# Row gather for the early experts: skipping unused rows by bounds check, with masked combine weights

A Trainium2 kernel in raw Bass, reviewed for correctness before it was run.

## The reference

~~~python
import jax, jax.numpy as jnp
from jax import lax
import numpy as np
D_MODEL = 1024
BATCH = 1
SEQ = 128
DEPTH = 1
DEC_BATCH = 1
DEC_SEQ = 256
PAST_LEN = 128
GRID_W = 64
D_MIX = D_MODEL
D_RNN = D_MIX // 2
D_FOURIER = D_MIX - D_RNN
RNN_HEADS = 8
RNN_HEAD_DIM = D_RNN // RNN_HEADS
CONV_W = 4
CONV_LEFT = 2
RG_C = 8.0
FOURIER_GROUPS = 4
FOURIER_GROUP_DIM = D_FOURIER // FOURIER_GROUPS
D_IN = 2 * D_RNN + D_FOURIER
N_GROUPS = 4
EXPERTS_PER_GROUP = 4
N_EXPERTS = N_GROUPS * EXPERTS_PER_GROUP
TOP_K = 2
D_EXPERT = D_MODEL // 2
ALPHA = (2.0 * DEPTH) ** 0.25
BETA = (8.0 * DEPTH) ** -0.25
LN_EPS = 1e-5
N_MOD = 6
kernel_name = "hybrid_rglru_fnet_hmoe_flow_step"
def layer_norm(x, g, b):
    xf = x.astype(jnp.float32)
    mu = jnp.mean(xf, axis=-1, keepdims=True)
    var = jnp.mean(jnp.square(xf - mu), axis=-1, keepdims=True)
    y = (xf - mu) * lax.rsqrt(var + LN_EPS)
    return (y * g.astype(jnp.float32) + b.astype(jnp.float32)).astype(x.dtype)
def pos_embed_2d(n, d, dtype):
    rows = n // GRID_W
    r = jnp.repeat(jnp.arange(rows, dtype=jnp.float32), GRID_W)
    col = jnp.tile(jnp.arange(GRID_W, dtype=jnp.float32), rows)
    q = d // 4
    freqs = 1.0 / (10000.0 ** (jnp.arange(q, dtype=jnp.float32) / q))
    ar = r[:, None] * freqs[None]
    ac = col[:, None] * freqs[None]
    emb = jnp.concatenate([jnp.sin(ar), jnp.cos(ar), jnp.sin(ac), jnp.cos(ac)], axis=-1)
    return emb.astype(dtype)
def centred_conv(x, w, b):
    n = x.shape[1]
    xp = jnp.pad(x, ((0, 0), (CONV_LEFT, CONV_W - 1 - CONV_LEFT), (0, 0)))
    out = xp[:, 0:n] * w[0]
    for k in range(1, CONV_W):
        out = out + xp[:, k:k + n] * w[k]
    return out + b
def block_diag(x, w, b):
    bsz, n, _ = x.shape
    xh = x.reshape(bsz, n, RNN_HEADS, RNN_HEAD_DIM)
    y = jnp.einsum('bnhi,hij->bnhj', xh, w).reshape(bsz, n, D_RNN)
    return y + b
def _lin_combine(left, right):
    a1, b1 = left
    a2, b2 = right
    return a1 * a2, a2 * b1 + b2
def rglru_scan(x, wa, ba, wi, bi, lam, h0, reverse):
    xf = x.astype(jnp.float32)
    r = jax.nn.sigmoid(block_diag(x, wa, ba).astype(jnp.float32))
    i = jax.nn.sigmoid(block_diag(x, wi, bi).astype(jnp.float32))
    log_a = -RG_C * r * jax.nn.softplus(-lam.astype(jnp.float32))
    a = jnp.exp(log_a)
    mult = jnp.sqrt(-jnp.expm1(2.0 * log_a))
    bt = mult * i * xf
    h0f = h0.astype(jnp.float32)
    if reverse:
        bt = bt.at[:, -1].add(a[:, -1] * h0f)
    else:
        bt = bt.at[:, 0].add(a[:, 0] * h0f)
    _, h = lax.associative_scan(_lin_combine, (a, bt), axis=1, reverse=reverse)
    final = h[:, 0] if reverse else h[:, -1]
    return h.astype(x.dtype), final.astype(x.dtype)
def rglru_bidir(x, wa, ba, wi, bi, lam, h0):
    hf, sf = rglru_scan(x, wa[0], ba[0], wi[0], bi[0], lam[0], h0[:, 0], False)
    hb, sb = rglru_scan(x, wa[1], ba[1], wi[1], bi[1], lam[1], h0[:, 1], True)
    return hf + hb, jnp.stack([sf, sb], axis=1)
def fourier_mix(x, w, b):
    bsz, n, _ = x.shape
    xg = x.reshape(bsz, n, FOURIER_GROUPS, FOURIER_GROUP_DIM).astype(jnp.float32)
    f = jnp.fft.fft2(xg, axes=(1, 3), norm='ortho').real.astype(x.dtype)
    y = jnp.einsum('bngi,gij->bngj', f, w).reshape(bsz, n, D_FOURIER)
    return y + b
def hier_moe(h, wg, bg, we, be, w_gate, w_up, w_down):
    bsz, n, d = h.shape
    t = h.reshape(bsz * n, d)
    ntok = t.shape[0]
    pg = jax.nn.softmax((t @ wg + bg).astype(jnp.float32), axis=-1)
    g = jnp.argmax(pg, axis=-1)
    p_top = jnp.take_along_axis(pg, g[:, None], axis=-1)
    le = (t @ we + be).astype(jnp.float32).reshape(ntok, N_GROUPS, EXPERTS_PER_GROUP)
    le_g = jnp.take_along_axis(le, g[:, None, None], axis=1)[:, 0]
    pe = jax.nn.softmax(le_g, axis=-1)
    v, idx = lax.top_k(pe, TOP_K)
    v = v / jnp.sum(v, axis=-1, keepdims=True)
    w_k = p_top * v
    eidx = g[:, None] * EXPERTS_PER_GROUP + idx
    comb = jnp.sum(jax.nn.one_hot(eidx, N_EXPERTS, dtype=jnp.float32) * w_k[..., None], axis=1)
    hg = jnp.einsum('td,edf->tef', t, w_gate)
    hu = jnp.einsum('td,edf->tef', t, w_up)
    hid = jax.nn.silu(hg) * hu * comb[..., None].astype(t.dtype)
    out = jnp.einsum('tef,efd->td', hid, w_down)
    return out.reshape(bsz, n, d)
def trunk_layer(x, mod, h0, p):
    sh1, sc1, g1, sh2, sc2, g2 = [mod[:, k, None, :] for k in range(N_MOD)]
    h = x * (1.0 + sc1) + sh1
    u = h @ p['w_in']
    xr = u[..., :D_RNN]
    gr = u[..., D_RNN:2 * D_RNN]
    xf = u[..., 2 * D_RNN:]
    xr = centred_conv(xr, p['conv_w'], p['conv_b'])
    yr, states = rglru_bidir(xr, p['rg_wa'], p['rg_ba'], p['rg_wi'], p['rg_bi'], p['rg_lam'], h0)
    yr = yr * jax.nn.gelu(gr)
    yf = fourier_mix(xf, p['fn_w'], p['fn_b'])
    mix = jnp.concatenate([yr, yf], axis=-1) @ p['w_out']
    x = layer_norm(ALPHA * x + g1 * mix, p['ln1_g'], p['ln1_b'])
    h2 = x * (1.0 + sc2) + sh2
    y2 = hier_moe(h2, p['router_g_w'], p['router_g_b'], p['router_e_w'], p['router_e_b'],
                  p['ex_w_gate'], p['ex_w_up'], p['ex_w_down'])
    x = layer_norm(ALPHA * x + g2 * y2, p['ln2_g'], p['ln2_b'])
    return x, states
def setup_inputs(seed: int = 0) -> dict:
    key = jax.random.key(seed)
    ks = jax.random.split(key, 40)
    f32 = jnp.float32
    def nrm(k, shape, s):
        return jax.random.normal(k, shape, f32) * s
    lam_u = jax.random.uniform(ks[13], (DEPTH, 2, D_RNN), f32, 0.9, 0.999)
    return {
        'x_prompt': nrm(ks[0], (BATCH, SEQ, D_MODEL), 1.0),
        'x_sample': nrm(ks[1], (DEC_BATCH, DEC_SEQ, D_MODEL), 1.0),
        'state_rglru': nrm(ks[2], (DEC_BATCH, DEPTH, 2, D_RNN), 0.5),
        'c': nrm(ks[3], (DEC_BATCH, D_MODEL), 1.0),
        'c_ctx': nrm(ks[4], (D_MODEL,), 1.0),
        'ln_in_g': 1.0 + nrm(ks[5], (D_MODEL,), 0.02),
        'ln_in_b': nrm(ks[6], (D_MODEL,), 0.02),
        'w_ada': nrm(ks[7], (DEPTH, D_MODEL, N_MOD * D_MODEL), 0.5 * D_MODEL ** -0.5),
        'b_ada': nrm(ks[8], (DEPTH, N_MOD * D_MODEL), 0.02),
        'w_in': nrm(ks[9], (DEPTH, D_MODEL, D_IN), D_MODEL ** -0.5),
        'conv_w': nrm(ks[10], (DEPTH, CONV_W, D_RNN), CONV_W ** -0.5),
        'conv_b': nrm(ks[11], (DEPTH, D_RNN), 0.02),
        'rg_wa': nrm(ks[12], (DEPTH, 2, RNN_HEADS, RNN_HEAD_DIM, RNN_HEAD_DIM), RNN_HEAD_DIM ** -0.5),
        'rg_ba': nrm(ks[14], (DEPTH, 2, D_RNN), 0.02),
        'rg_wi': nrm(ks[15], (DEPTH, 2, RNN_HEADS, RNN_HEAD_DIM, RNN_HEAD_DIM), RNN_HEAD_DIM ** -0.5),
        'rg_bi': nrm(ks[16], (DEPTH, 2, D_RNN), 0.02),
        'rg_lam': jnp.log(lam_u) - jnp.log1p(-lam_u),
        'fn_w': nrm(ks[17], (DEPTH, FOURIER_GROUPS, FOURIER_GROUP_DIM, FOURIER_GROUP_DIM), FOURIER_GROUP_DIM ** -0.5),
        'fn_b': nrm(ks[18], (DEPTH, D_FOURIER), 0.02),
        'w_out': nrm(ks[19], (DEPTH, D_MIX, D_MODEL), BETA * D_MIX ** -0.5),
        'ln1_g': 1.0 + nrm(ks[20], (DEPTH, D_MODEL), 0.02),
        'ln1_b': nrm(ks[21], (DEPTH, D_MODEL), 0.02),
        'router_g_w': nrm(ks[22], (DEPTH, D_MODEL, N_GROUPS), D_MODEL ** -0.5),
        'router_g_b': nrm(ks[23], (DEPTH, N_GROUPS), 0.01),
        'router_e_w': nrm(ks[24], (DEPTH, D_MODEL, N_EXPERTS), D_MODEL ** -0.5),
        'router_e_b': nrm(ks[25], (DEPTH, N_EXPERTS), 0.01),
        'ex_w_gate': nrm(ks[26], (DEPTH, N_EXPERTS, D_MODEL, D_EXPERT), D_MODEL ** -0.5),
        'ex_w_up': nrm(ks[27], (DEPTH, N_EXPERTS, D_MODEL, D_EXPERT), D_MODEL ** -0.5),
        'ex_w_down': nrm(ks[28], (DEPTH, N_EXPERTS, D_EXPERT, D_MODEL), BETA * D_EXPERT ** -0.5),
        'ln2_g': 1.0 + nrm(ks[29], (DEPTH, D_MODEL), 0.02),
        'ln2_b': nrm(ks[30], (DEPTH, D_MODEL), 0.02),
    }
def reference(x_prompt, x_sample, state_rglru, c, c_ctx, ln_in_g, ln_in_b, w_ada, b_ada, w_in,
              conv_w, conv_b, rg_wa, rg_ba, rg_wi, rg_bi, rg_lam, fn_w, fn_b, w_out, ln1_g, ln1_b,
              router_g_w, router_g_b, router_e_w, router_e_b, ex_w_gate, ex_w_up, ex_w_down,
              ln2_g, ln2_b):
    n_lat = x_sample.shape[1]
    xp = layer_norm(x_prompt, ln_in_g, ln_in_b)
    xs = layer_norm(x_sample + pos_embed_2d(n_lat, D_MODEL, x_sample.dtype)[None], ln_in_g, ln_in_b)
    silu_c = jax.nn.silu(c)
    silu_ctx = jax.nn.silu(c_ctx)[None]
    new_states = []
    for l in range(DEPTH):
        p = {
            'w_in': w_in[l], 'conv_w': conv_w[l], 'conv_b': conv_b[l],
            'rg_wa': rg_wa[l], 'rg_ba': rg_ba[l], 'rg_wi': rg_wi[l], 'rg_bi': rg_bi[l], 'rg_lam': rg_lam[l],
            'fn_w': fn_w[l], 'fn_b': fn_b[l], 'w_out': w_out[l], 'ln1_g': ln1_g[l], 'ln1_b': ln1_b[l],
            'router_g_w': router_g_w[l], 'router_g_b': router_g_b[l],
            'router_e_w': router_e_w[l], 'router_e_b': router_e_b[l],
            'ex_w_gate': ex_w_gate[l], 'ex_w_up': ex_w_up[l], 'ex_w_down': ex_w_down[l],
            'ln2_g': ln2_g[l], 'ln2_b': ln2_b[l],
        }
        mod_ctx = (silu_ctx @ w_ada[l] + b_ada[l]).reshape(1, N_MOD, D_MODEL)
        mod_lat = (silu_c @ w_ada[l] + b_ada[l]).reshape(-1, N_MOD, D_MODEL)
        h0_ctx = jnp.zeros((xp.shape[0], 2, D_RNN), xp.dtype)
        xp, st_ctx = trunk_layer(xp, mod_ctx, h0_ctx, p)
        new_states.append(st_ctx)
        xs, _ = trunk_layer(xs, mod_lat, state_rglru[:, l], p)
    new_state_rglru = jnp.stack(new_states, axis=1)
    return (xp, xs, new_state_rglru)
_drawn_inputs = setup_inputs
def setup_inputs(seed=0):
    import zlib
    import numpy as np
    out = dict(_drawn_inputs(seed))
    spreads = {}
    factors = {'state_rglru': 6.233,
     'rg_ba': 8.0,
     'rg_bi': 6.576,
     'fn_b': 25.2,
     'ln1_g': 2.905,
     'ln1_b': 2.694,
     'router_g_b': 21.77,
     'router_e_b': 41.8,
     'ln2_g': 8.628,
     'ln2_b': 8.138}
    for name, (base, spread) in spreads.items():
        noise = np.random.default_rng([zlib.crc32(name.encode()), seed]).standard_normal(out[name].shape)
        drawn = base * np.exp(spread * noise) if base else spread * noise
        out[name] = __import__('jax').numpy.asarray(drawn.astype(out[name].dtype))
    for name, factor in factors.items():
        out[name] = (out[name] * factor).astype(out[name].dtype)
    return out
~~~

## The kernel before

This version passed the check below.

Parts that the change does not touch are left out, as marked.

~~~python
from contextlib import ExitStack
import numpy as np
import concourse.bass as bass
from concourse import mybir
F32 = mybir.dt.float32
F32R = mybir.dt.float32r
BF16 = mybir.dt.bfloat16
I32 = mybir.dt.int32
ALU = mybir.AluOpType
ACT = mybir.ActivationFunctionType
AX = mybir.AxisListType
P = 128
D = 1024
KD = D // P
SEQ = 128
LAT = 256
TOK = SEQ + LAT
NT = TOK // P
DR = D // 2
CR = DR // P
FG = 4
NE = 16
NG = 4
EPG = NE // NG
FE = D // 2
KF = FE // P
GRID_W = 64
ALPHA = 2.0 ** 0.25
LN_EPS = 1e-5
W = SEQ + 3 + LAT + 1
TC = [0, SEQ + 3, SEQ + 3 + P]
SEG = [(0, SEQ), (SEQ + 3, LAT)]
SEGC = [(0, SEQ), (SEQ, LAT)]
XW = W + 3
UNIT = 4096
RING = 6
SLOTS = 7
NP1 = 17
HALF = P // 2
CAP = P
PASSES = TOK // CAP
NSLOT = 2 * TOK
HS = NSLOT // 2
XCOL = NSLOT + CAP
NU = 3 * NE
LAST = NE - 1
G2_AT = NE - 3
BY_ROWS = 7
EMPTY = NSLOT + CAP
C_ID = 0
C_COD16 = 128
C_COD4 = C_COD16 + 16
C_SUM = C_COD4 + 4
C_ROW = C_SUM + NG + NE
C_SEG = C_ROW + 4
C_IOTA = C_SEG + 3 * NE
NCONST = C_IOTA + NSLOT
F_CH, F_CTX, F_LAT = 0, 256, 512
F_TRI = F_LAT + 2 * 512
NDFT = F_TRI + 2 * P
A_C, A_CTX, A_BADA, A_LNG, A_LNB, A_CW, A_CB, A_L1G, A_L1B, NA = 0, 8, 16, 64, 72, 80, 96, 100, 108, 116
B_BA, B_BI, B_LAM, B_ST, B_FB, NB = 0, 8, 16, 24, 32, 36
SH1, SC1, G1, SH2, SC2, G2 = range(6)
def constants():
# ... lines 65 to 90 left out
    k = np.arange(GRID_W, dtype=np.float32)[:, None] * freqs[None]
    pos = np.concatenate([np.sin(k), np.cos(k)], axis=-1).astype(np.float32)
    return c, f, pos
def build(nc, t):
    ctx = ExitStack()
    with ctx:
        def sem(name):
            return ctx.enter_context(nc.semaphore(name))
# ... lines 99 to 101 left out
        RB = UNIT * 4
# ... lines 103 to 106 left out
        place = [o]
        def keep(name, shape, dt=F32):
            n = int(np.prod(shape[1:])) * (2 if dt == BF16 else 4)
            n = (n + 31) // 32 * 32
            place[0] += n
            return at(name, place[0] - n, shape, dt)
        cst0 = place[0]
        cst = keep("cst", [P, NCONST])
        tri_ones = keep("tri_ones", [P, 2, P], BF16)
        marks16 = keep("marks16", [P, NT, NE], BF16)
        before16 = keep("before16", [P, NT, NE], BF16)
        strow = at("strow", place[0], [P, P])
        mrow = keep("mrow", [P, 512])
        cond32 = keep("cond32", [P, KD, 38])
        mod0 = place[0]
        modT = keep("modT", [P, 6 * KD, 2])
        cols = keep("cols", [P, NA + NB])
        cond = keep("cond", [P, KD, 2])
        cmod = keep("cmod", [P, 2, KD, 2])
        bga = keep("bga", [P, 16])
        slotd = at("slotd", place[0], [P, 2, NT])
        ab = at("ab", place[0] + 32, [P, 2])
        spl = keep("spl", [P, 6, 8])
        stat = keep("stat", [P, NT, 16])
        selq = keep("selq", [P, 4], F32R)
        stin = keep("stin", [P, 16])
        small = keep("small", [P, 8])
        pw = keep("pw", [P, 2, NT])
        wk = keep("wk", [P, 2, NT])
        comb = keep("comb", [P, NT, NE])
        totoff = keep("totoff", [P, 2, NE])
        io = keep("io", [P, 1 + PASSES, NE])
        cnt = keep("cnt", [P, 1 + NE + PASSES * NE], I32)
        rowid = keep("rowid", [P, 2, NT], I32)
        wr = keep("wr", [P, KD, 32])
        rb = keep("rb", [P, NG + NE])
        lg = keep("lg", [P, NT, NG + NE])
        router0 = place[0]
        rt = keep("rt", [P, 8, NT, NE])
        oh5 = at("oh5", router0, [P, NT, NG + NE])
        mark5 = at("mark5", router0 + 256, [P, NT, NG + NE])
        top5 = at("top5", router0 + 512, [P, 2, NT, 5])
        stq = at("stq", place[0], [P, 24])
        rs = keep("rs", [P, 12, NT])
        seltmp = at("seltmp", router0, [P, TOK])
        A0 = place[0]
        bg1 = at("bg1", A0 + 10240, [P, D])
        g1p = at("g1p", A0 + 14336, [P, 2, 512], F32R)
        lgT = at("lgT", A0, [P, TOK])
        tmp2 = at("tmp2", A0 + 10240, [P, 2, D])
        h2T = at("h2T", A0 + 18432, [P, KD, TOK])
        h2H = at("h2H", A0 + 30720, [P, NT, D], F32R)
        h2L = at("h2L", A0 + 43008, [P, NT, D], F32R)
        B0 = A0 + 39296
        rows0 = A0 + 55680
        end = rows0 + 8 * D * 4
        assert end <= base + nc.sbuf_bytes_remaining
        sel = at("sel", A0, [P, NT, NSLOT], F32R)
        Prow = at("Prow", A0 + 9216, [P, 2, TOK])
        selA = at("selA", A0 + 26624, [P, 2, HS])
        xTa = at("xTa", A0 + 12288, [P, KD // 2, XCOL])
        xTb = at("xTb", rows0, [P, KD // 2, XCOL])
# ... lines 169 to 173 left out
        selT = [at("selT0", A0 + 40960, [P, TOK], F32R), at("selT1", A0 + 70016, [P, TOK], F32R)]
        y12 = at("y12", A0 + 43008, [P, NT, D])
        yh = at("yh", A0, [P, D], F32R)
        yl = at("yl", A0 + 4096, [P, D], F32R)
        part = [at("part0", A0, [P, D]), at("part1", A0 + 4096, [P, D])]
        stage0 = cst0 + (C_IOTA + P + 7) // 8 * 8 * 4
        stage = at("stage", stage0, [P, D])
        selt = at("selt", stage0 + D * 4, [P, NT, P])
        assert stage0 + (D + NT * P) * 4 <= mod0
# ... lines 183 to 195 left out
        Z = at("Z", o, [P, 2, NT, 2 * P]); o += 2 * NT * 2 * P * 4
# ... lines 197 to 214 left out
        PS = ctx.enter_context(nc.psum_tensor("PS", [P, 8, 512], F32))
        s = {n: sem(n) for n in (
            "const_in iota_in rowA_in rowB_in lnin_in wbd_in smallw_in ln1_in ln2_in rtr_in cols_ps "
            "cols_sb cond_done zeroed ln_xhat xT_ps xT_sb mrow_sb modT_ps mod_sb h_done win_ps win_sb "
            "conv_done gate_ps gate_act rec_v mult_done q_done ta_done sq_done scan_done gelu_t gelu_th "
            "gelu_done yr_done mixed_ps mixed_sb z_ps z_sb f_ps yf_sb g1p_done row_ps row_sb mix_ps x1n "
# ... lines 221 to 241 left out
        slot_rows = nc.dram_tensor("slot_rows", (EMPTY + 16, D), F32).ap()
# ... lines 243 to 251 left out
        WIN_UNIT = [2, 5, 6]
        CONSUMED = [0, 1, 3, 4, 2, 7, 8, 5, 9, 10, 6, 13, 14, 11, 15, 16, 12]
        ISSUED = [0, 1, 2, 3, 4, 5, 6, 7, 9, 10, 8, 13, 14, 11, 15, 16, 12]
        WOUT_UNIT = [11, 15]
        PIECES = [[(0, 0, 512), (1, 512, 512)], [(2, 0, 512), (3, 512, 512)], [(4, 0, 512), (5, 512, 256), (1, 768, 256)]]
        def consumed(u):
            return CONSUMED.index(u) + 1
        GATE_WITHIN = {5: 1, 6: 3, 7: 4, 8: 6}
        GATE_AFTER = {4: 0, 5: 2, 7: 5, 8: 7}
        ADA = [(SH1, 0), (SC1, 0), (SH1, 1), (SC1, 1), (G1, 0), (G1, 1), (SH2, 0), (SH2, 1), (SC2, 0), (SC2, 1),
               (G2, 0), (G2, 1)]
        ADA_UNIT = [0, 1, 3, 4, 7, 8, 9, 10, 13, 14, 16, 12]
        GA, GB, GG1, GD, GE = range(5)
        MEMBERS = [(0, 1), (2, 3), (4, 5), (6, 7, 8, 9), (10, 11)]
        SUM_BANK = [6, 6, 6, 5, 1]
        COL_PS = [(7, 0), (7, 16), None, (4, 0), (0, 0)]
        COL_COUNT = {GA: 1, GB: 2, GD: 3, GE: 4}
# ... lines 269 to 279 left out
        BACK = [2, 6, 2]
# ... lines 281 to 311 left out
        REST = [(0, 1), (5, 6), (3, 4)]
# ... lines 313 to 331 left out
        def _(sp):
# ... lines 333 to 357 left out
            for v, e, j in [order[v] for v in (2, 3, RING, 0, 4, 5, 1)] + order[SLOTS:]:
# ... lines 359 to 367 left out
                if v == 1:
                    sp.dma_start(slot_rows[:, :], t["empty"].partition_broadcast(EMPTY + 16)).then_inc(s["empty_in"], 16)
            sp.wait_ge(s["unit_used"], NU - SLOTS + 1)
            for r, n in enumerate(("ln2_g", "ln2_b")):
# ... lines 372 to 374 left out
            def again(k, pb, e):
                sp.wait_ge(s["ov_acc"], k * NT + 1)
                for j in range(3):
                    w = experts[j][:, bass.ds(e, 1)]
                    sp.dma_start(expert_view(ring[j], j),
                                 w.rearrange("p a h c n -> p (a h) c n" if j == 2 else "p a k n -> p (a k) n"))\
                        .then_inc(s["ov_in"], 16)
            overflow(sp, most, again)
            for i in range(NT):
                dst = t["y_prompt"][0] if i == 0 else t["y_sample"][0, (i - 1) * P:i * P]
                for n, (c0, w_) in enumerate(((0, D),) if i < NT - 1 else ((0, 512), (512, 512))):
                    sp.wait_ge(s["fin_done"], i + n + 1)
                    sp.dma_start(dst[:, c0:c0 + w_], y12[:, i, c0:c0 + w_]).then_inc(s["out_done"], 16)
            sp.wait_ge(s["out_done"], 16 * (NT + 1))
        @block.scalar
        def _(act):
# ... lines 391 to 410 left out
            def ada_rows(g):
# ... lines 412 to 414 left out
                elif g:
                    act.wait_ge(s["modT_ps"], {GB: 1, GG1: 2, GE: 3}[g])
                act.copy(mrow[:, :], PS[:, SUM_BANK[g], :]).then_inc(s["mrow_sb"], 1)
            def x_cols(i):
# ... lines 419 to 588 left out
            def x_in(e):
# ... lines 590 to 598 left out
                def few():
                    act.copy(dst[:, 0:KD // 2, 0:HALF], xTa[:, :, bass.ds(off, HALF)])
                    act.copy(dst[:, KD // 2:, 0:HALF], xTb[:, :, bass.ds(off, HALF)]).then_inc(s["xs_ready"], 1)
                def many():
                    act.copy(dst[:, 0:KD // 2, :], xTa[:, :, bass.ds(off, CAP)])
                    act.copy(dst[:, KD // 2:, :], xTb[:, :, bass.ds(off, CAP)]).then_inc(s["xs_ready"], 1)
                fork(act, n, few, many)
            def gate_tanh(e):
# ... lines 607 to 658 left out
            def again(k, pb, e):
                off = act.value_load(cnt[0:1, bass.ds(pb * NE + e + 1 + NE, 1)], min_val=0, max_val=NSLOT)
                act.wait_ge(s["ov_acc"], k * NT + 1)
                act.copy(xs[0][:, 0:KD // 2, :], xTa[:, :, bass.ds(off, CAP)])
                act.copy(xs[0][:, KD // 2:, :], xTb[:, :, bass.ds(off, CAP)]).then_inc(s["ov_xs"], 1)
                act.wait_ge(s["ov_g"], k + 1)
                act.activation(sg[:, :], PS[:, 0, :], ACT.Tanh, scale=0.5).then_inc(s["ov_sg"], 1)
# ... lines 666 to 673 left out
        def _(dve):
            n_step = [0]
            n_norm = [0]
            def step(ins):
                n_step[0] += 1
                ins.then_inc(s["dve_step"], 1)
# ... lines 680 to 703 left out
            for i in range(NT):
                dve.wait_ge(x_in[i], 16)
                if i > 0:
                    x = xn[:, i, :]
                    dve.wait_ge(pos_in[0], 32)
                    dve.wait_ge(pos_in[i], 32)
                    step(dve.tensor_tensor(x[:, D // 2:], x[:, D // 2:], pos[:, 0, :], ALU.add))
                    link(dve.tensor_tensor(x[:, 0:D // 2], x[:, 0:D // 2], pos[:, i, :], ALU.add))
                norm_var(xn[:, i, :], stat[:, i, :])
# ... lines 713 to 737 left out
            def mod_out(g):
# ... lines 739 to 744 left out
                sub = c0 - base
                dve.wait_ge(s["modT_ps"], COL_COUNT[g])
                link(dve.tensor_tensor(
                    modT[:, base:base + gap * n_m, :].rearrange("p (m b) t -> p m b t", b=gap)[:, :, sub:sub + 4, :],
# ... lines 749 to 786 left out
            for b in range(2):
# ... lines 788 to 797 left out
                for it in range(4 * b, 4 * b + 4):
                    c, d = it // 2, it % 2
                    for n, (c0, m) in enumerate(SEG):
# ... lines 801 to 805 left out
                        if n == 0:
                            step(sc_)
                    sc_.then_inc(s["scan_done"], 1)
                    dve.wait_ge(s["scan_done"], it + 1)
# ... lines 810 to 817 left out
            dve.wait_ge(s["mrow_sb"], GG1 + 1)
            step(dve.tensor_copy(selq[:, :], cst[:, C_SUM:C_SUM + 4]))
            link(dve.tensor_copy(g1p[:, 0, :], mrow[:, :]))
            dve.tensor_tensor(g1p[:, 1, :], mrow[:, :], g1p[:, 0, :].bitcast(F32), ALU.subtract).then_inc(s["g1p_done"], 1)
            dve.wait_ge(s["lnin_in"], 32)
            for i in range(NT):
                link(dve.tensor_tensor(xn[:, i, :], xn[:, i, :], lnin[:, 0, :], ALU.mult))
                step(dve.tensor_tensor(xn[:, i, :], xn[:, i, :], lnin[:, 1, :], ALU.add))
            dve.wait_ge(s["dve_step"], n_step[0])
            dve.wait_ge(s["p1_used"], consumed(WIN_UNIT[2]))
            for c in range(CR):
                dve.wait_ge(s["gelu_done"], c + 1)
                for (c0, m), (k0, _) in zip(SEG, SEGC):
                    step(dve.scalar_tensor_tensor(out=mixT[:, c, k0:k0 + m], in0=xc[:, c, c0:c0 + m],
                                                  scalar=0.5, in1=gr[:, c, c0:c0 + m], op0=ALU.mult, op1=ALU.mult))
                dve.wait_ge(s["dve_step"], n_step[0])
                dve.nop().then_inc(s["yr_done"], 1)
            dve.wait_ge(s["bg1_in"], 16)
            for q in range(2):
                dve.wait_ge(s["row_ps"], q + 1)
                b0 = 2 + 4 * q
                step(dve.tensor_tensor(rows[:, q, :], PS[:, b0:b0 + 2, :].rearrange("p a n -> p (a n)"), bg1[:, :], ALU.add))
                dve.wait_ge(s["dve_step"], n_step[0])
                dve.nop().then_inc(s["row_sb"], 1)
# ... lines 842 to 914 left out
            og, first = oh5[:, :, 0:NG], oh5[:, :, NG:]
            oh1, oh2, pair, asg = rt[:, 4], rt[:, 5], rt[:, 6], marks16[:, :, :]
            mx2, top = rs[:, 0:4, :].rearrange("p a i -> p i a"), rs[:, 4:8, :].rearrange("p a i -> p i a")
            link(dve.scalar_tensor_tensor(out=rt[:, 7], in0=first, scalar=-2e30, in1=el, op0=ALU.mult, op1=ALU.add))
            first_max(by_group(rt[:, 7]), C_COD4, by_group(oh2), mx2, by_group(rt[:, 4]), top)
            og4 = og.unsqueeze(3).broadcast_to([P, NT, NG, EPG])
            link(dve.tensor_tensor(pair, first, oh2, ALU.add))
            dve.tensor_tensor(by_group(asg), by_group(pair), og4, ALU.mult).then_inc(s["assign_done"], 1)
            link(dve.tensor_tensor(by_group(pair), by_group(pair), og4, ALU.mult))
            link(dve.tensor_tensor_scan(rt[:, 7].rearrange("p i e -> p (i e)"), cst[:, C_SEG:C_SEG + NT * NE],
                                        pair.rearrange("p i e -> p (i e)"), 0.0, ALU.mult, ALU.add))
            dve.tensor_tensor(before16[:, :, :], rt[:, 7], pair, ALU.subtract).then_inc(s["assign_done"], 1)
            step(dve.tensor_tensor(by_group(oh1), by_group(first), og4, ALU.mult))
            step(dve.tensor_tensor(by_group(oh2), by_group(oh2), og4, ALU.mult))
            low_part(1)
            dve.wait_ge(s["rank_ps"], 1)
            place_ps = PS[:, 0, 0:NT * NE].rearrange("p (i e) -> p i e", e=NE)
            dve.wait_ge(s["dve_step"], n_step[0])
            step(dve.tensor_tensor(rt[:, 7], place_ps, oh1, ALU.mult))
            step(dve.tensor_tensor(rt[:, 6], place_ps, oh2, ALU.mult))
            step(dve.tensor_copy(totoff[:, :, :], PS[:, 0, NT * NE:(NT + 2) * NE].rearrange("p (a e) -> p a e", e=NE)))
            dve.wait_ge(s["dve_step"], n_step[0] - 1)
            step(dve.tensor_reduce(pw[:, 0, :], rt[:, 7], AX.X, ALU.add))
            step(dve.tensor_reduce(pw[:, 1, :], rt[:, 6], AX.X, ALU.add))
            dve.wait_ge(s["dve_step"], n_step[0])
            dve.nop().then_inc(s["pw_done"], 1)
            def pick(m):
                h, i = m // NT, m % NT
                need(dve, "sel_done", m - 1)
                dve.tensor_scalar(selA[:, m % 2, :], cst[:, C_IOTA + h * HS:C_IOTA + (h + 1) * HS], pw[:, 0, i:i + 1],
                                  None, ALU.is_equal).then_inc(s["selA_done"], 1)
            def pick2(m):
                h, i = m // NT, m % NT
                dve.wait_ge(s["selA_done"], m + 1)
                dve.scalar_tensor_tensor(out=sel[:, i, h * HS:(h + 1) * HS], in0=cst[:, C_IOTA + h * HS:C_IOTA + (h + 1) * HS],
                                         scalar=pw[:, 1, i:i + 1], in1=selA[:, m % 2, :], op0=ALU.is_equal, op1=ALU.add)\
                    .then_inc(s["sel_done"], 1)
            dve.wait_ge(s["iota_in"], 16)
            dve.wait_ge(s["h2b_ps"], NT)
            for m in range(2 * NT):
                if m == 2:
                    low_part(2)
                pick(m)
                pick2(m)
            tot, off = totoff[:, 0, :], totoff[:, 1, :]
            link(dve.tensor_reduce(small[:, 0:1], tot, AX.X, ALU.max))
            step(dve.tensor_copy(cnt[:, 0:1], small[:, 0:1]))
            step(dve.tensor_copy(cnt[:, 1:1 + NE], tot))
            for pb in range(PASSES):
                step(dve.tensor_scalar(cnt[:, 1 + NE + pb * NE:1 + NE + (pb + 1) * NE], off, float(pb * CAP),
                                       float(NSLOT), ALU.add, ALU.min))
            dve.wait_ge(s["dve_step"], n_step[0])
            dve.nop().then_inc(s["route_done"], 1)
            for q in range(1 + PASSES):
                row = cst[:, C_ROW + q:C_ROW + q + 1]
                link(dve.tensor_scalar(io[:, q, :], off, row, 1.0, ALU.add, ALU.add))
                link(dve.scalar_tensor_tensor(out=io[:, q, :], in0=tot, scalar=row, in1=io[:, q, :], op0=ALU.is_gt,
                                              op1=ALU.mult))
                dve.tensor_scalar(io[:, q, :], io[:, q, :], -1.0, None, ALU.add).then_inc(s["io_done"], 1)
            far, inv = rs[:, 4:6, :], rs[:, 6:8, :]
            for j, oh in enumerate((oh1, oh2)):
                link(dve.tensor_tensor(rt[:, 6], oh, off.unsqueeze(1).broadcast_to([P, NT, NE]), ALU.mult))
                link(dve.tensor_reduce(far[:, j, :], rt[:, 6], AX.X, ALU.add))
            link(dve.tensor_tensor(far, pw[:, :, :], far, ALU.subtract))
            link(dve.tensor_scalar(far, far, float(CAP), None, ALU.is_ge))
            link(dve.tensor_scalar(inv, pw[:, :, :], totoff[:, 1, BY_ROWS:BY_ROWS + 1], None, ALU.is_ge))
            link(dve.tensor_tensor(inv, inv, far, ALU.max))
            link(dve.tensor_scalar(far, pw[:, :, :], -1.0, float(EMPTY), ALU.mult, ALU.add))
            link(dve.tensor_tensor(inv, inv, far, ALU.mult))
            dve.tensor_tensor(rowid[:, :, :], pw[:, :, :], inv, ALU.add).then_inc(s["rowid_done"], 1)
            gaps, over, gap = mark5[:, :, 0:NG], mark5[:, :, NG:2 * NG], rs[:, 8, :]
            step(dve.tensor_tensor(over, gl, wide(mx0, NG), ALU.subtract))
            link(dve.tensor_tensor(gaps, mx2, mx1, ALU.subtract))
            link(dve.tensor_tensor(gaps, gaps, og, ALU.mult))
            link(dve.tensor_reduce(gap, gaps, AX.X, ALU.add))
            dve.nop().then_inc(s["gap_done"], 1)
            dve.wait_ge(s["st_ps"], 1)
            mod_out(GE)
            dve.tensor_copy(strow[0:8, :], PS[0:8, 1, 0:P]).then_inc(s["st_row"], 1)
            dve.wait_ge(s["pos_pool"], 2)
            total, ratio = rs[:, 10, :], rs[:, 9, :]
            link(dve.tensor_reduce(total, mark5[:, :, 2 * NG:3 * NG], AX.X, ALU.add))
            link(dve.tensor_scalar(rs[:, 11, :], ratio, 1.0, None, ALU.add))
            link(dve.tensor_tensor(total, total, rs[:, 11, :], ALU.mult))
            link(dve.reciprocal(wk[:, 0, :], total))
            link(dve.tensor_tensor(wk[:, 1, :], wk[:, 0, :], ratio, ALU.mult))
            step(dve.tensor_tensor(rt[:, 6], oh1, wide(wk[:, 0, :], NE), ALU.mult))
            link(dve.tensor_tensor(rt[:, 7], oh2, wide(wk[:, 1, :], NE), ALU.mult))
            dve.tensor_tensor(comb[:, :, :], rt[:, 6], rt[:, 7], ALU.add).then_inc(s["comb_done"], 1)
            counts = {}
            def silu(e):
                if e < LAST:
                    counts[e] = tokens_of(dve, e)
                dve.wait_ge(s["sg_done"], e + 1)
                fork(dve, counts[e],
                     lambda: dve.scalar_tensor_tensor(out=sg[:, 0:FE // 2], in0=sg[:, 0:FE // 2], scalar=1.0,
                                                      in1=PS[:, gate_bank(e), 0:FE // 2], op0=ALU.add, op1=ALU.mult)
                     .then_inc(s["silu_done"], 1),
                     lambda: dve.scalar_tensor_tensor(out=sg[:, :], in0=sg[:, :], scalar=1.0, in1=PS[:, gate_bank(e), :],
                                                      op0=ALU.add, op1=ALU.mult).then_inc(s["silu_done"], 1))
            def hid_part(bank, h):
                cs = slice(h * (FE // 2), (h + 1) * (FE // 2))
                return dve.scalar_tensor_tensor(out=hid[:, cs].rearrange("p (c q) -> p q c", c=2),
                                                in0=sg[:, cs].rearrange("p (q c) -> p q c", c=2), scalar=0.5,
                                                in1=PS[:, bank, cs].rearrange("p (q c) -> p q c", c=2),
                                                op0=ALU.mult, op1=ALU.mult)
            def hidden(e):
                used(dve, unit(e, 1))
                dve.wait_ge(s["silu_done"], e + 1)
                need(dve, "ht_ps", e)
                fork(dve, counts[e], lambda: hid_part(up_bank(e), 0).then_inc(s["hid_done"], 1),
                     lambda: (hid_part(up_bank(e), 0), hid_part(up_bank(e), 1).then_inc(s["hid_done"], 1)))
            def choose(e):
                if e == BY_ROWS:
                    dve.wait_ge(s["io_done"], 1 + PASSES)
                    dve.wait_ge(s["prow_sb"], 1)
                    dve.wait_ge(s["comb_done"], 1)
                    dve.wait_ge(s["disp_sb"], 2 * KD)
                n = e - BY_ROWS
                need(dve, "selT_done", n)
                need(dve, "c_ps", NT * (n - 1))
                def rows_of(q):
                    dve.tensor_scalar(seltmp[:, :], Prow[:, 0, :], io[:, q, e:e + 1], None, ALU.is_equal)\
                        .then_inc(s["selA2"], 1)
                    dve.wait_ge(s["selA2"], n + 1)
                    dve.scalar_tensor_tensor(out=selT[e % 2][:, :], in0=Prow[:, 1, :], scalar=io[:, q, e:e + 1],
                                             in1=seltmp[:, :], op0=ALU.is_equal, op1=ALU.add).then_inc(s["selT_done"], 1)
                fork(dve, counts[e], lambda: rows_of(0), lambda: rows_of(1))
            def y_low(e):
                dve.wait_ge(s["yh_done"], e - BY_ROWS + 1)
                high, low = y_parts(e)
                fork(dve, counts[e],
                     lambda: dve.tensor_tensor(low[:, 0:512], PS[:, 3, :], high[:, 0:512].bitcast(F32), ALU.subtract)
                     .then_inc(s["yl_done"], 1),
                     lambda: dve.tensor_tensor(low[:, :], PS[:, 3:5, :].rearrange("p a n -> p (a n)"),
                                               high[:, :].bitcast(F32), ALU.subtract).then_inc(s["yl_done"], 1))
            def add_rows(e):
                k = e - 1 - BY_ROWS
                i, j = k // 2, k % 2
                dve.wait_ge(s["got_in"], 16 * (k + 1))
                dve.wait_ge(s["acc_done"], NT * k + i + 1)
                dve.scalar_tensor_tensor(out=y12[:, i, :], in0=stage[:, :], scalar=wk[:, j, i:i + 1], in1=y12[:, i, :],
                                         op0=ALU.mult, op1=ALU.add).then_inc(s["sum_done"], 1)
            def gather(e, i):
                n = e - BY_ROWS
                dve.wait_ge(s["c_ps"], NT * n + i + 1)
                src, y = both(c_banks(e, i)), halves(y12[:, i, :])
                if n == 0:
                    dve.tensor_scalar(y, src, comb[:, i, e:e + 1], None, ALU.mult).then_inc(s["acc_done"], 1)
                else:
                    dve.wait_ge(s["acc_done"], NT * (n - 1) + i + 1)
                    need(dve, "sum_done", min(n, 2 * NT))
                    dve.scalar_tensor_tensor(out=y, in0=src, scalar=comb[:, i, e:e + 1], in1=y,
                                             op0=ALU.mult, op1=ALU.add).then_inc(s["acc_done"], 1)
            def settle(i):
                m = y12[:, i, :]
                dve.wait_ge(s["acc_done"], NT * (LAST - 1 - BY_ROWS) + i + 1)
                dve.wait_ge(s["sum_done"], 2 * NT)
                link(dve.tensor_tensor(m, m, g2r[:, 1, :], ALU.mult))
                dve.scalar_tensor_tensor(out=m, in0=xn[:, i, :], scalar=ALPHA, in1=m, op0=ALU.mult, op1=ALU.add)\
                    .then_inc(s["settle_done"], 1)
            def slot_marks():
                dve.wait_ge(s["st_out"], 16)
                dve.wait_ge(s["modT_ps"], COL_COUNT[GE])
                link(dve.tensor_scalar(slotd[:, :, :], pw[:, :, :], totoff[:, 1, LAST:], None, ALU.subtract))
                number = cst[:, C_IOTA:C_IOTA + P]
                for i in range(NT):
                    link(dve.tensor_scalar(selt[:, i, :], number, slotd[:, 0, i:i + 1], None, ALU.is_equal))
                    dve.scalar_tensor_tensor(out=selt[:, i, :], in0=number, scalar=slotd[:, 1, i:i + 1], in1=selt[:, i, :],
# ... lines 1084 to 1148 left out
            def from_ps():
                dve.wait_ge(s["c_ps"], NT * (NE - BY_ROWS))
                for i in range(NT):
                    dve.tensor_copy(halves(y12[:, i, :]), both(REST[i])).then_inc(s["ov_back"], 1)
                dve.wait_ge(s["ov_back"], NT)
                dve.nop().then_inc(s["ov_acc"], 1)
            def to_ps():
                for i in range(NT):
                    dve.tensor_copy(both(REST[i]), halves(y12[:, i, :])).then_inc(s["ov_back"], 1)
                dve.wait_ge(s["ov_back"], 2 * NT)
            def again(k, pb, e):
# ... lines 1160 to 1165 left out
                hid_part(1, 1).then_inc(s["ov_hid"], 1)
                row = io[:, bass.ds(pb + 1, 1), bass.ds(e, 1)].rearrange("p a b -> p (a b)")
                dve.tensor_scalar(seltmp[:, :], Prow[:, 0, :], row, None, ALU.is_equal).then_inc(s["ov_selA"], 1)
                dve.wait_ge(s["ov_selA"], k + 1)
# ... lines 1170 to 1174 left out
                for i in range(NT):
                    dve.wait_ge(s["ov_c"], k * NT + i + 1)
                    dve.wait_ge(s["ov_acc"], k * NT + i + 1)
                    dve.scalar_tensor_tensor(out=gsum[:, :], in0=PS[:, 5:7, :].rearrange("p a n -> p (a n)"),
                                             scalar=comb[:, i, bass.ds(e, 1)], in1=g2r[:, 1 if i else 0, :],
                                             op0=ALU.mult, op1=ALU.mult).then_inc(s["ov_part"], 1)
                    dve.wait_ge(s["ov_part"], k * NT + i + 1)
                    dve.tensor_tensor(y12[:, i, :], y12[:, i, :], gsum[:, :], ALU.add).then_inc(s["ov_acc"], 1)
                dve.wait_ge(s["ov_acc"], k * NT + NT + 1)
            overflow(dve, most, again, from_ps, to_ps)
            def rest_var(i):
                st = stat[:, i, :]
                dve.wait_ge(s["c_ps"], NT * (LAST - BY_ROWS) + i + 1)
                step(dve.bn_stats(st[:, 0:6], PS[:, REST[i][0], :]))
                link(dve.bn_stats(st[:, 6:12], PS[:, REST[i][1], :]))
                link(dve.bn_aggr(st[:, 12:14], st[:, 0:12].rearrange("p (a b) -> p a b", b=6)))
                dve.tensor_scalar(st[:, 13:14], st[:, 13:14], LN_EPS, None, ALU.add).then_inc(s["var_done"], 1)
            def spread(i):
                st, m = stat[:, i, :], y12[:, i, :]
                if i == 0:
                    dve.wait_ge(s["ln2_in"], 32)
                step(dve.scalar_tensor_tensor(out=halves(m), in0=both(REST[i]), scalar=st[:, 12:13], in1=halves(ln2[:, 0, :]),
                                              op0=ALU.subtract, op1=ALU.mult))
                norm_root(st)
# ... lines 1199 to 1208 left out
        def _(pool):
# ... lines 1210 to 1230 left out
                tg, g = xpad[:, c, 0:W], gr[:, c, :]
                pool.wait_ge(s["win_sb"], 8 + c + 1)
                link(pool.tensor_tensor(tg, g, g, ALU.mult))
                link(pool.tensor_scalar(tg, tg, 0.044715, 1.0, ALU.mult, ALU.add))
                pool.tensor_tensor(tg, tg, g, ALU.mult).then_inc(s["gelu_t"], 1)
                pool.wait_ge(s["gelu_th"], c + 1)
                link(pool.tensor_scalar(tg, tg, 1.0, None, ALU.add))
                pool.tensor_tensor(g, g, tg, ALU.mult).then_inc(s["gelu_done"], 1)
            pool.dma_start(wr[:, :, 0:NG], t["router_g_w"][0].rearrange("(k p) n -> p k n", p=P)).then_inc(s["rtr_in"], 16)
            pool.dma_start(wr[:, :, NG:NG + NE], t["router_e_w"][0].rearrange("(k p) n -> p k n", p=P)).then_inc(s["rtr_in"], 16)
            pool.dma_start(rb[:, 0:NG], t["router_g_b"].partition_broadcast(P)).then_inc(s["rtr_in"], 16)
            pool.dma_start(rb[:, NG:], t["router_e_b"].partition_broadcast(P)).then_inc(s["rtr_in"], 16)
            pool.wait_ge(s["ln1_in"], 32)
            for i in range(NT - 1):
                pool.wait_ge(s["xh_ps"], 2 * i + 2)
                link(pool.tensor_tensor(xn[:, i, :], xn[:, i, :], rows[:, 2, :], ALU.mult))
                pool.tensor_tensor(xn[:, i, :], xn[:, i, :], rows[:, 3, :], ALU.add).then_inc(s["x1_done"], 1)
            pool.wait_ge(s["sel_done"], 2 * NT)
            pool.wait_ge(s["x1_done"], NT)
            pool.memset(xTa[:, :, NSLOT:], 0.0)
            pool.memset(xTb[:, :, NSLOT:], 0.0).then_inc(s["tail0"], 1)
            pool.wait_ge(s["st_row"], 1)
            pool.dma_start(t["new_state"], strow[0:2 * CR, :]).then_inc(s["st_out"], 16)
            pool.wait_ge(s["st_out"], 16)
            link(pool.tensor_scalar(xn[:, 0, :], xn[:, 0, :], ALPHA, None, ALU.mult))
            pool.wait_ge(s["rowid_done"], 1)
            pool.wait_ge(s["row_out"], 32 * BY_ROWS)
            for k in range(2 * NT):
                need(pool, "sum_done", k)
                pool.indirect_dma_start(stage[:, :], None, slot_rows,
                                        bass.IndirectOffsetOnAxis(ap=rowid[:, k % 2, k // 2:k // 2 + 1], axis=0))\
                    .then_inc(s["got_in"], 16)
            pool.wait_ge(s["g2_sb"], 4)
            pool.wait_ge(s["acc_done"], NT * (LAST - 1 - BY_ROWS) + 1)
            link(pool.tensor_tensor(y12[:, 0, :], y12[:, 0, :], g2r[:, 0, :], ALU.mult))
            pool.tensor_tensor(y12[:, 0, :], y12[:, 0, :], xn[:, 0, :], ALU.add).then_inc(s["pool_settled"], 1)
        @block.tensor
        def _(pe):
            ident = cst[:, C_ID:C_ID + P]
            pe.wait_ge(s["const_in"], 16)
            pe.wait_ge(s["rowA_in"], 16)
            pe.transpose(PS[:, 7, 0:NA], rowA[0:NA, :], cst[0:NA, C_ID:C_ID + NA])
            pe.wait_ge(s["rowB_in"], 16)
            pe.transpose(PS[:, 7, NA:NA + NB], rowB[0:NB, :], cst[0:NB, C_ID:C_ID + NB]).then_inc(s["cols_ps"], 1)
            def ada_sums(n, ks=range(KD)):
                g = next(i for i, m in enumerate(MEMBERS) if n in m)
                m = n - MEMBERS[g][0]
                last = n == MEMBERS[g][-1]
                u = ADA_UNIT[n]
                if u in half_in:
                    pe.wait_ge(half_in[u], 16)
                else:
                    p1_loaded(pe, u)
                w = unit3(ring[(ADA_UNIT[n] + 1) % RING])
                if m == 0 and ks[0] == 0:
                    if g == GB:
                        pe.wait_ge(s["mrow_sb"], 1)
                    elif g == GG1:
                        pe.wait_ge(s["mixed_sb"], 1)
                    elif g == GD:
                        pe.wait_ge(s["gate_act"], 8)
                    elif g == GE:
                        pe.wait_ge(s["h2T_sb"], 1)
                for k in ks:
# ... lines 1295 to 1301 left out
            def ada_cols(g):
# ... lines 1303 to 1305 left out
                for q in range(4):
                    mm = pe.matmul(PS[:, bank, p0 + 2 * n_m * q:p0 + 2 * n_m * (q + 1)], mrow[:, q * P:(q + 1) * P],
                                   cst[:, C_SUM:C_SUM + 2 * n_m], start=True, stop=True)
                mm.then_inc(s["modT_ps"], 1)
            def g1_row(q):
                pe.wait_ge(s["g1p_done"], 1)
# ... lines 1312 to 1494 left out
            for i in range(NT + 2):
# ... lines 1496 to 1499 left out
                if i < NT:
                    for j in range(NT):
                        mm = pe.matmul(PS[:, 0, NE * i:NE * (i + 1)], tri_ones[:, 1, :], before16[:, j, :],
                                       start=False, stop=(j == NT - 1))
            mm.then_inc(s["rank_ps"], 1)
            ada_sums(11, range(KD // 2, KD))
# ... lines 1506 to 1521 left out
            for q in range(2):
                for i in range(NT):
                    mm = pe.matmul(PS[:, q, i * P:(i + 1) * P], pw[:, q, i:i + 1].broadcast_to([P, P]), ident,
                                   start=True, stop=True)
            mm.then_inc(s["prow_ps"], 1)
# ... lines 1527 to 1532 left out
            for n in range(4, 2 * KD):
# ... lines 1534 to 1537 left out
                if n == KD:
                    pe.wait_ge(s["prow_sb"], 1)
                    ada_cols(GE)
                    pe.wait_ge(s["state_done"], 8)
                    pe.transpose(PS[0:8, 1, 0:P], stin[:, 0:8], ident).then_inc(s["st_ps"], 1)
# ... lines 1543 to 1750 left out
_INS = ["x_prompt", "x_sample", "w_ada", "w_in", "rg_wa", "rg_wi", "fn_w", "w_out", "router_g_w", "router_e_w",
        "router_g_b", "router_e_b", "ex_w_gate", "ex_w_up", "ex_w_down", "ln1_g", "ln1_b", "ln2_g", "ln2_b"]
_COLS_A = ["c", "c_ctx", "b_ada", "ln_in_g", "ln_in_b", "conv_w", "conv_b", "ln1_g", "ln1_b"]
_COLS_B = ["rg_ba", "rg_bi", "rg_lam", "state_rglru", "fn_b"]
def kernel(**inputs):
# ... lines 1756 to 1768 left out
    t = {n: nc.dram_tensor("in_" + n, a.shape, mybir.dt.from_np(a.dtype), kind="ExternalInput").ap()
         for n, a in arrays.items()}
    outs = {"y_prompt": (1, SEQ, D), "y_sample": (1, LAT, D), "new_state": (8, P)}
    for n, shape in outs.items():
        t[n] = nc.dram_tensor("out_" + n, shape, F32, kind="ExternalOutput").ap()
# ... lines 1774 to 1777 left out
~~~

## The change

Tokens whose expert does not go through `slot_rows`, or whose rank lies past the capacity, used to fetch a zero row at index `EMPTY`. The change lets the indirect DMA drop those rows through `bounds_check=EMPTY - 1, oob_is_err=False`, so no bytes move for them. `stage` is cleared once beforehand. A new weight table `wrow`, equal to `wk` times a 0/1 validity mask, cancels whatever a skipped partition of `stage` still holds.

~~~diff
--- before.py
+++ after.py
@@ -137,8 +137,9 @@
         totoff = keep("totoff", [P, 2, NE])
         io = keep("io", [P, 1 + PASSES, NE])
         cnt = keep("cnt", [P, 1 + NE + PASSES * NE], I32)
         rowid = keep("rowid", [P, 2, NT], I32)
+        wrow = keep("wrow", [P, 2, NT])
         wr = keep("wr", [P, KD, 32])
         rb = keep("rb", [P, NG + NE])
         lg = keep("lg", [P, NT, NG + NE])
         router0 = place[0]
@@ -978,10 +979,12 @@
             link(dve.tensor_tensor(far, pw[:, :, :], far, ALU.subtract))
             link(dve.tensor_scalar(far, far, float(CAP), None, ALU.is_ge))
             link(dve.tensor_scalar(inv, pw[:, :, :], totoff[:, 1, BY_ROWS:BY_ROWS + 1], None, ALU.is_ge))
             link(dve.tensor_tensor(inv, inv, far, ALU.max))
-            link(dve.tensor_scalar(far, pw[:, :, :], -1.0, float(EMPTY), ALU.mult, ALU.add))
-            link(dve.tensor_tensor(inv, inv, far, ALU.mult))
+            way = rt[:, 6, 0, 0:2 * NT].rearrange("p (j i) -> p j i", j=2)
+            link(dve.tensor_scalar(way, pw[:, :, :], -1.0, float(EMPTY), ALU.mult, ALU.add))
+            link(dve.tensor_scalar(far, inv, -1.0, 1.0, ALU.mult, ALU.add))
+            link(dve.tensor_tensor(inv, inv, way, ALU.mult))
             dve.tensor_tensor(rowid[:, :, :], pw[:, :, :], inv, ALU.add).then_inc(s["rowid_done"], 1)
             gaps, over, gap = mark5[:, :, 0:NG], mark5[:, :, NG:2 * NG], rs[:, 8, :]
             step(dve.tensor_tensor(over, gl, wide(mx0, NG), ALU.subtract))
             link(dve.tensor_tensor(gaps, mx2, mx1, ALU.subtract))
@@ -997,8 +1000,9 @@
             link(dve.tensor_scalar(rs[:, 11, :], ratio, 1.0, None, ALU.add))
             link(dve.tensor_tensor(total, total, rs[:, 11, :], ALU.mult))
             link(dve.reciprocal(wk[:, 0, :], total))
             link(dve.tensor_tensor(wk[:, 1, :], wk[:, 0, :], ratio, ALU.mult))
+            step(dve.tensor_tensor(wrow[:, :, :], wk[:, :, :], far, ALU.mult))
             step(dve.tensor_tensor(rt[:, 6], oh1, wide(wk[:, 0, :], NE), ALU.mult))
             link(dve.tensor_tensor(rt[:, 7], oh2, wide(wk[:, 1, :], NE), ALU.mult))
             dve.tensor_tensor(comb[:, :, :], rt[:, 6], rt[:, 7], ALU.add).then_inc(s["comb_done"], 1)
             counts = {}
@@ -1052,9 +1056,9 @@
                 k = e - 1 - BY_ROWS
                 i, j = k // 2, k % 2
                 dve.wait_ge(s["got_in"], 16 * (k + 1))
                 dve.wait_ge(s["acc_done"], NT * k + i + 1)
-                dve.scalar_tensor_tensor(out=y12[:, i, :], in0=stage[:, :], scalar=wk[:, j, i:i + 1], in1=y12[:, i, :],
+                dve.scalar_tensor_tensor(out=y12[:, i, :], in0=stage[:, :], scalar=wrow[:, j, i:i + 1], in1=y12[:, i, :],
                                          op0=ALU.mult, op1=ALU.add).then_inc(s["sum_done"], 1)
             def gather(e, i):
                 n = e - BY_ROWS
                 dve.wait_ge(s["c_ps"], NT * n + i + 1)
@@ -1254,12 +1258,15 @@
             pool.wait_ge(s["st_out"], 16)
             link(pool.tensor_scalar(xn[:, 0, :], xn[:, 0, :], ALPHA, None, ALU.mult))
             pool.wait_ge(s["rowid_done"], 1)
             pool.wait_ge(s["row_out"], 32 * BY_ROWS)
+            pool.wait_ge(s["modT_ps"], COL_COUNT[GE])
+            link(pool.memset(stage[:, :], 0.0))
             for k in range(2 * NT):
                 need(pool, "sum_done", k)
                 pool.indirect_dma_start(stage[:, :], None, slot_rows,
-                                        bass.IndirectOffsetOnAxis(ap=rowid[:, k % 2, k // 2:k // 2 + 1], axis=0))\
+                                        bass.IndirectOffsetOnAxis(ap=rowid[:, k % 2, k // 2:k // 2 + 1], axis=0),
+                                        bounds_check=EMPTY - 1, oob_is_err=False)\
                     .then_inc(s["got_in"], 16)
             pool.wait_ge(s["g2_sb"], 4)
             pool.wait_ge(s["acc_done"], NT * (LAST - 1 - BY_ROWS) + 1)
             link(pool.tensor_tensor(y12[:, 0, :], y12[:, 0, :], g2r[:, 0, :], ALU.mult))
~~~

## The check

The check is the build for the chip, then a run in the instruction-level simulator with its race detector on. The run must end, and the outputs must be finite and agree with the reference within bounds. The ways it can end:

A. it passes
B. a data race: two accesses to the same memory (SBUF, PSUM or DRAM) that nothing orders, a PSUM bank conflict among them
C. a semaphore race: a wait that different increments can meet, or an increment or clear that is not ordered with a wait and can change what the wait sees
D. deadlock or hang: instructions wait on each other for ever, whether the build finds the cycle, the simulator stops, or the run times out
E. NaN or inf turns up in an output or on the way
F. wrong values: finite, but they differ from the reference by more than the check allows
G. a read of memory that was never written or still holds another tile's data, or an access out of bounds
H. the build refuses the kernel: no space, an operand or instruction that the hardware rules do not allow, or a check of the builder such as low-precision accumulation
I. the chip stops the program with an error

## The review, before the run

**Index and mask arithmetic.** `inv` is 0 or 1 after the `ALU.max`. `far = inv * -1 + 1` is taken before `inv` is overwritten, and each instruction of the chain is wrapped in `link`. With `EMPTY = 768 + 128 = 896`, `rowid` is `pw` (below 768) for a valid row and exactly 896 otherwise. The bound 895 therefore rejects only the 896 entries. All values are small integers, exact in fp32 and in the I32 output. `far`, `wk`, `wrow` and `rowid` all have the order `[P, 2, NT]`, and `add_rows` uses `wrow[:, j, i:i + 1]` with the same `j = k % 2`, `i = k // 2` as the gather.

**Temporary `way`.** It takes six floats of `rt[:, 6]`, whose last reader was the linked `tensor_reduce` into `far`. `oh1` and `oh2` are `rt[:, 4]` and `rt[:, 5]`. `mark5` ends 496 bytes into the router area, while `rt[:, 6]` begins at 1152. `rt[:, 6]` is next written for `comb`, long after `way` was read.

**Longer life of `far`.** `far` is `rs[:, 4:6]` and must now survive to the `wrow` multiply. The visible writes in between go to `rs[:, 8]`, `rs[:, 10]` and `rs[:, 11]`, and `ratio` is `rs[:, 9]`. `stq` overlays `rs` rows 0 to 7, and its use is not shown. The DVE code between the two points is visible except for part of `mod_out`, which writes `modT`. A clash would need another engine to write `stq` in that window, which looks unlikely.

**`wrow` ordering.** It follows two linked writes of `wk`. It is only a `step`, but the following `link` on `rt[:, 7]` waits for a cumulative count that includes it. `add_rows` comes later on the same engine.

**The clear of `stage`.** `stage0` is 1408 bytes past `cst0`, so `stage` covers bytes 1408 to 5504. That is iota columns from 352 up, `tri_ones`, `marks16`, `before16`, `strow` and the front of `mrow`.
- Iota readers finish before `sel_done` reaches `2 * NT`, which the pool engine has waited for. The columns that `slot_marks` reads end at 348.
- The PE reads of `tri_ones`, `marks16` and `before16` precede `rank_ps`, then DVE work, then `rowid_done`.
- The `strow` store is waited with `st_out` at 16.
- The last `mrow` read is covered by the new `modT_ps` wait at 4. It was already implied, because DVE waits for the same count in `mod_out(GE)` before raising `st_row`. The wait adds no cycle.

`link(pool.memset(...))` finishes before the first gather is issued.

**Gather loop.** There are six gathers. Each raises `got_in` by 16, DVE waits for `16 * (k + 1)`, and `need(pool, "sum_done", k)` keeps the next gather behind the last reader. A skipped partition holds zero or an earlier finite row, and its weight is 0, so no NaN arises. `slot_rows` is still filled completely through `empty`.

**Space.** `wrow` takes 32 bytes and moves `A0` and everything placed from it. From `cst0`, the kept tensors come to 13,760 bytes and the overlay area to 88,448. Six 16,384-byte ring slots, plus 12,288 bytes if `xn` sits in the omitted lines, bring the sum to about 212,800 bytes above `base`. The Trainium skill's SBUF page leaves about 208 KiB, or 212,992 bytes, after the descriptor scratch. It appears to fit, with only a few hundred bytes left less `base`. Later offsets are relative to `A0`, so overlays keep their relations, and 32 bytes preserves alignment.

**Least trusted place.** The `assert end <= base + nc.sbuf_bytes_remaining` after the 32-byte shift deserves the least trust. Next is the meaning of `bounds_check` as a largest row index whose violators leave the destination untouched and still complete the semaphore.

Chances: A 0.81, B 0.04, C 0.01, D 0.02, E 0.02, F 0.03, G 0.02, H 0.04, I 0.01.

Forecast: A

## The result

The version passed the check. It also gave the right result on a Trainium2 chip.

## An earlier try

An earlier version of this change produced NaN or inf:

~~~text
NonfiniteError: stage_117 has 340 nan elements, 0.2593994140625%
~~~

From that version to this one:

~~~diff
--- before.py
+++ after.py
@@ -1253,18 +1253,20 @@
             pool.wait_ge(s["x1_done"], NT)
             pool.memset(xTa[:, :, NSLOT:], 0.0)
             pool.memset(xTb[:, :, NSLOT:], 0.0).then_inc(s["tail0"], 1)
             pool.wait_ge(s["st_row"], 1)
             pool.dma_start(t["new_state"], strow[0:2 * CR, :]).then_inc(s["st_out"], 16)
             pool.wait_ge(s["st_out"], 16)
             link(pool.tensor_scalar(xn[:, 0, :], xn[:, 0, :], ALPHA, None, ALU.mult))
             pool.wait_ge(s["rowid_done"], 1)
             pool.wait_ge(s["row_out"], 32 * BY_ROWS)
+            pool.wait_ge(s["modT_ps"], COL_COUNT[GE])
+            link(pool.memset(stage[:, :], 0.0))
             for k in range(2 * NT):
                 need(pool, "sum_done", k)
                 pool.indirect_dma_start(stage[:, :], None, slot_rows,
                                         bass.IndirectOffsetOnAxis(ap=rowid[:, k % 2, k // 2:k // 2 + 1], axis=0),
                                         bounds_check=EMPTY - 1, oob_is_err=False)\
                     .then_inc(s["got_in"], 16)
             pool.wait_ge(s["g2_sb"], 4)
             pool.wait_ge(s["acc_done"], NT * (LAST - 1 - BY_ROWS) + 1)
             link(pool.tensor_tensor(y12[:, 0, :], y12[:, 0, :], g2r[:, 0, :], ALU.mult))
~~~

## Which parts matter

Each of these was run through the same check:

- the change without its part at lines 982 to 983 (from `link(dve.tensor_scalar(far, pw[:, :, :], -1.0, float(EMPTY), ALU.mult,`) of the kernel before: gave wrong values ("output 0 (1, 128, 1024): relative error 8.018e-01 (under 2e-2 is asked for); farthest at (0, 97, 357): 76.81299591064453 for 3.4035704135894775 / output 1 (1, 256, 1024): relative error 1.230e+00 (under 2e-2 is asked for); farthest at (0, 251, 267): 54.926246643066406 for -23.364547729492188 / output 2 (1, 1, 2, 512): relative error 3.205e-06 (under 2e-2 is asked for); farthest at (0, 0, 0, 391): -5.398624897003174 for -5.3986029624938965")
- the change without its part at lines 1258 to 1258 (from `for k in range(2 * NT):`) of the kernel before: produced NaN or inf ("NonfiniteError: stage_117 has 340 nan elements, 0.2593994140625%")

## Why

**The clear of `stage` decides it.** A partition whose `rowid` is 896 is dropped by `bounds_check=EMPTY - 1, oob_is_err=False`, so it keeps what `stage` held before. In `add_rows` that content is multiplied by a `wrow` of 0. Zero cancels any finite number, but zero times NaN is NaN. The line that makes the content finite is `link(pool.memset(stage[:, :], 0.0))`. The earlier try and the run without the part at line 1258 both lacked it, and both gave `stage_117 has 340 nan elements`.

The count can be explained from the layout. `NCONST` is 220 + 768 = 988 floats, or 3952 bytes, and `keep` rounds `cst` up to 3968. `stage` covers bytes 1408 to 5504 from `cst0`, so it includes those 16 padding bytes, which no visible code writes. That is four NaN words per partition, and 340 = 4 × 85. The printed share, 0.2593994140625%, is 340 of 128 × 1024. The reading that 85 partitions were still unfilled is an inference; the tool message does not print positions.

**Order of the clear.** In the kernel before, the first gather wrote all of `stage` at the same point in the pool program, and that kernel passed. The older contents were therefore already finished with. The waits show it:
- The readers of the iota columns under `stage` end before `sel_done` reaches `2 * NT`; `slot_marks` reads iota later, but only columns below 348.
- The PE reads of `tri_ones` and `before16` end before `rank_ps`, which leads through DVE to `rowid_done`.
- The `strow` store ends at `st_out` 16.
- The last `mrow` reader raises `modT_ps`. DVE waits for that count in `mod_out(GE)` before it raises `st_row`.

The new `pool.wait_ge(s["modT_ps"], COL_COUNT[GE])` thus repeats an order that already held. No run drops that wait alone, so its necessity is not tested.

**The mask must outlive the index arithmetic.** The old lines reused `far` for `EMPTY - pw`. The new code puts that number in `way` and keeps `far` as 1 for a valid row and 0 for an invalid one, computed before `inv` is overwritten. With this part left out, `far` still held `EMPTY - pw` when `wrow` was formed. Valid rows were then weighted `EMPTY - pw` times too heavily, a factor between 129 and 896, and masked rows were not cancelled. That run gave relative errors of 8.018e-01 and 1.230e+00. Output 2, the state, stayed at 3.205e-06; the state is stored from `strow` and does not go through these weights.

**Stale rows in later gathers.** From the second gather on, a skipped partition may hold another expert's row. `scalar=wrow[:, j, i:i + 1]` removes it, with the same `j` and `i` as the gather's `k % 2` and `k // 2`. Using `wk` there would add the stale row (not run).

**Counts and space.** Six gathers raise `got_in` to 96, and `add_rows` waits for `16 * (k + 1)`. `need(pool, "sum_done", k)` holds each gather behind the previous reader. The run ended, so skipped rows still let the DMA complete its semaphore. The build passed, so the `end` assertion held after `wrow` took 32 bytes.

**Not settled.** Nothing shown says whether any expert exceeded `CAP` in these inputs, nor how much time the skipped rows save.

## On a chip

A simulator pass alone would leave open whether the chip's bounds-checked gather leaves a skipped partition untouched and still completes its semaphore. The reported right result on a Trainium2 chip answers the second point for the case run there. On the first it shows less: the zero weight would also have cancelled any finite value written to a skipped partition, so the result does not prove that the partition was untouched. The earlier try has no chip run shown; its NaN comes from the simulator's filling of unwritten memory, so what the chip's padding bytes would have held is open.

## The review in hindsight

The forecast was right. The deciding step was "A skipped partition holds zero or an earlier finite row, and its weight is 0, so no NaN arises", together with the trace that each earlier user of `stage`'s bytes is finished before the memset.

One real gap is in the list of what `stage` covers: "iota columns from 352 up, `tri_ones`, `marks16`, `before16`, `strow` and the front of `mrow`". It leaves out the 16 bytes between 3952 and 3968 that `keep` adds after `cst`. Rounding 988 × 4 up to a multiple of 32 would have shown them. Without them every word under `stage` looks written, and the clear looks like mere caution, while the runs show that the kernel fails without it.

The place named as least trusted, the `end` assertion, held. The review also found correctly that the `modT_ps` wait was already implied, and that `far` is taken before `inv` is overwritten.

## What to carry to other kernels

When a transfer that filled a whole buffer is changed to skip some rows, ask what the skipped rows hold at the first trip and at every later one. A zero weight cancels stale finite data but not NaN or inf, so check that every element of the buffer holds a finite value before its first partial fill; here a full clear did that. For a buffer laid over older tensors, include the alignment padding between them, since it may never have been written. When a scratch tensor becomes a mask that must live on, check every write to it between the mask's computation and its last read, and move those elsewhere.
